# A change to a kernel

A Trainium2 kernel in raw Bass. Each change is traced through the code before it is run; then its result is given, and at the end why.

## The inputs

From the reference program:

~~~python
D_MODEL = 1024
BATCH = 1
SEQ = 256
DEPTH = 2
POOL_WINDOWS = (2, 4, 8, 16)
POOL_WIDTH = 512
POOL_GROUP = POOL_WIDTH // len(POOL_WINDOWS)
N_HEADS = 8
HEAD_DIM = 64
ATTN_WIDTH = N_HEADS * HEAD_DIM
MOBA_BLOCK = 256
MOBA_TOP_K = 3
Q_CHUNK = 64
ROPE_THETA = 10000.0
N_BRANCH = 2
IN_WIDTH = POOL_WIDTH + 3 * ATTN_WIDTH + N_BRANCH * D_MODEL
D_FF = 2816
EPS = 1e-6
NEG = -1e30
GRID_W = 64
NA_HEADS = 8
NA_HEAD_DIM = 64
NA_WIN_ROWS = 8
NA_WIN_COLS = 16
NA_W = NA_HEADS * NA_HEAD_DIM
RET_HEADS = 4
RET_QK_DIM = 128
RET_V_DIM = 256
RET_CHUNK = 128
RET_QK_W = RET_HEADS * RET_QK_DIM
RET_V_W = RET_HEADS * RET_V_DIM
ROPE_BASE = 10000.0
IN_SIZES = (NA_W, NA_W, NA_W, RET_QK_W, RET_QK_W, RET_V_W, RET_V_W, D_MODEL, D_MODEL)
IN_SPLITS = tuple(int(s) for s in np.cumsum(IN_SIZES)[:-1])
D_IN = int(sum(IN_SIZES))
CONV_W = 3
PLE_DIM = 256
LN_EPS = 1e-5
GN_EPS = 1e-6
DEEPNORM_ALPHA = (2.0 * DEPTH) ** 0.25
DEEPNORM_BETA = (8.0 * DEPTH) ** -0.25
def setup_inputs(seed=0):
    out = dict(first_inputs(seed))
    for name, value in second_inputs(seed + 1).items():
        if name != "x":
            out[name + "_2"] = value
    return out
def setup_inputs(seed=0):
    import zlib
    import numpy as np
    out = dict(_drawn_inputs(seed))
    spreads = {}
    factors = {'q_norm': 4.513,
     'k_norm': 4.336,
     'na_rpb_2': 59.161,
     'ret_decay_f_2': 24.512,
     'ret_decay_b_2': 24.624,
     'w_branch_a_2': 2.713,
     'conv_b_2': 8.0}
    for name, (base, spread) in spreads.items():
        noise = np.random.default_rng([zlib.crc32(name.encode()), seed]).standard_normal(out[name].shape)
        drawn = base * np.exp(spread * noise) if base else spread * noise
        out[name] = __import__('jax').numpy.asarray(drawn.astype(out[name].dtype))
    for name, factor in factors.items():
        out[name] = (out[name] * factor).astype(out[name].dtype)
    return out
~~~

## The kernel

This version passes the check below. Parts that the changes do not touch are left out, as marked.

~~~python
from contextlib import ExitStack
import numpy as np
import concourse.bass as bass
from concourse import mybir
F32 = mybir.dt.float32
F32R = mybir.dt.float32r
ACT = mybir.ActivationFunctionType
ALU = mybir.AluOpType
P = 128
T = 256
D = 1024
DT = D // P
TT = T // P
DEPTH = 2
D_FF = 2816
PAIRS = D_FF // T
HEADS, HEAD_DIM = 8, 64
HALVES = HEADS // 2
WINDOWS = (2, 4, 8, 16)
POOL_EDGE = max(WINDOWS)
RET_HEADS, RET_QK, RET_V = 4, 128, 256
GRID_W, NA_ROWS, NA_COLS = 64, 8, 16
# ... lines 23 to 34 left out
FFN_CHUNKS = 3 * PAIRS
MIX1 = 24
MIX2 = 42
CHUNKS = (2 * FFN_CHUNKS + MIX1, MIX2 + FFN_CHUNKS)
# ... lines 39 to 41 left out
C_FFN1, C_MIX, C_FFN2, C_GATE, C_SCALE, C_Q, C_K = 0, 8, 16, 24, 40, 44, 45
COLS1 = 46
FT = 2 * D_FF // P
C_G1, C_B1, C_G2, C_B2, C_TAP, C_CONVB = 0, 8, 16, 24, 32, 32 + 3 * FT
C_LF = C_CONVB + FT
C_LB = C_LF + RET_HEADS
COLS2 = C_LB + RET_HEADS
# ... lines 49 to 57 left out
    def __init__(self, sem, hybrid, second=0, setup=0, between=0):
        self.sem = sem
        self.per = (hybrid, second)
        self.before = (setup, setup + DEPTH * hybrid + between)
class Place:
    def __init__(self, kind, layer):
        self.kind, self.layer = kind, layer
    def at(self, signal, n):
        return self.layer * signal.per[self.kind] + (signal.before[self.kind] + n)
    def uses(self, c, turn=0):
        return self.layer * USES[self.kind] + (self.kind * DEPTH * USES[0] + c // SLOTS) + turn
# ... lines 69 to 77 left out
def hybrid_and_neighbourhood_kernel(nc, xT, stream, cols1, cols2, pool_w, pT, rpb, consts, out):
    ctx = ExitStack()
    with ctx:
        def sb(name, shape, dt=F32):
            return ctx.enter_context(nc.sbuf_tensor(name, shape, dt))
        def sem(name):
            return ctx.enter_context(nc.semaphore(name))
        def signal(name, hybrid, second=0, setup=0, between=0):
            return Signal(sem(name), hybrid, second, setup, between)
# ... lines 87 to 95 left out
        br_hi, br_lo = br_parts[:, 0, :, :], br_parts[:, 1, :, :]
        hid_hi = sb("hid_hi", [P, 2, T], F32R)
        hid_lo = sb("hid_lo", [P, 2, T], F32R)
        ple_hi = sb("ple_hi", [P, 2, T], F32R)
        ple_lo = sb("ple_lo", [P, 2, T], F32R)
        konst = sb("konst", [P, CONSTS])
        col1 = sb("col1", [P, DEPTH + 1, COLS1])
        col2 = sb("col2", [P, DEPTH, COLS2])
        cur = sb("cur", [P, COLS2])
        gain1 = sb("gain1", [P, DT])
        small = sb("small", [P, 8])
        eps6, eps5, minus_half, floor0 = small[:, 0:1], small[:, 1:2], small[:, 2:3], small[:, 7:8]
        decay = sb("decay", [P, 4, DEPTH * 2 * RET_HEADS])
# ... lines 109 to 114 stand in the diff
        stat = sb("stat", [P, 2, 8])
        group = sb("group", [P, 2, TT, 12])
        soft = sb("soft", [P, 2, TT, T])
# ... lines 118 to 126 left out
        work = area0
# ... lines 128 to 146 left out
        ple_out = area3
# ... lines 148 to 151 left out
        z_pairs = area5[:, 0:2, :]
        decays = area5[:, :, :].rearrange("p (h m) t -> p h (m t)", h=RET_HEADS)
        banks = [ctx.enter_context(nc.psum_tensor(f"bank{b}", [P, 2, T], F32)) for b in range(4)]
        gate_two = ctx.enter_context(nc.psum_tensor("gate_two", [P, 2, 2, T], F32))
        up_two = ctx.enter_context(nc.psum_tensor("up_two", [P, 2, 2, T], F32))
# ... lines 157 to 163 stand in the diff
        mean_of = konst[:, K_MEAN:K_MEAN + P]
        head_mean = konst[:, K_HEAD:K_HEAD + P:HEAD_DIM]
        def table(k):
            return konst[:, k:k + T].unsqueeze(1).broadcast_to([P, 2, T])
# ... lines 168 to 177 left out
        col1_in, col2_in = sem("col1_in"), sem("col2_in")
        matrices_in, konst_in = sem("matrices_in"), sem("konst_in")
        small_set = sem("small_set")
        out_done = sem("out_done")
        decay_step, decay_scal = sem("decay_step"), sem("decay_scal")
        cur_ready = signal("cur_ready", 1, 1)
        x_ready = signal("x_ready", 3 * HALVES, setup=HALVES)
        gain_ready = signal("gain_ready", 1, setup=1)
        xg_hi = signal("xg_hi", 3 * DT, setup=DT)
        xg_ready = signal("xg_ready", 3 * DT, setup=DT)
        sq_ready = signal("sq_ready", 3 * HALVES, setup=HALVES)
        sq_sum = signal("sq_sum", 3 * (HALVES - 1))
# ... lines 190 to 212 left out
        mix_evac = signal("mix_evac", 16, 32)
# ... lines 214 to 249 left out
        xs_hi = signal("xs_hi", 0, 2 * DT, between=DT)
        xs_ready = signal("xs_ready", 0, 2 * DT, between=DT)
# ... lines 252 to 272 left out
        base_ready = signal("base_ready", 0, 4)
# ... lines 274 to 284 stand in the diff
        block = ctx.enter_context(nc.Block())
        @block.sync
        def _(sp):
            sp.dma_start(col1[:, :, :].rearrange("p l c -> p (l c)"), cols1).then_inc(col1_in, 16)
# ... lines 289 to 306 left out
        def _(pool):
# ... lines 308 to 316 left out
            def power(out, base):
                return pool.tensor_tensor(out, base, minus_half.unsqueeze(1).broadcast_to([P, *base.shape[1:]])
                                          if len(base.shape) > 2 else minus_half.broadcast_to([P, TT]), ALU.pow)
            def rest(out, whole, upper):
                return pool.tensor_tensor(out, whole, upper.bitcast(F32), ALU.subtract)
            def norm(here, n):
                pool.wait_ge(ms_ready.sem, here.at(ms_ready, n + 1))
                power(rs[:, :], ms[:, :]).then_inc(rs_ready.sem, 1)
                for k in range(DT):
                    pool.wait_ge(xn_hi.sem, here.at(xn_hi, DT * n + k + 1))
                    rest(in_lo[:, k, :], work_of[n][:, k, :], in_hi[:, k, :]).then_inc(xn_ready.sem, 1)
            def merged_lower(here, merged, upper, lower):
                for j in range(HALVES):
                    pool.wait_ge(merged_hi.sem, here.at(merged_hi, j + 1))
# ... lines 331 to 347 stand in the diff
                    pool.wait_ge(sq_ready.sem, here.at(sq_ready, HALVES * (n - 1) + j + 1))
# ... lines 349 to 355 stand in the diff
                sum_squares(here, 1)
                norm(here, 1)
                for p in range(HALVES):
                    pool.wait_ge(qk_var_ready.sem, here.at(qk_var_ready, p + 1))
                    power(qk_rs[:, :, 4 * p:4 * p + 4], qk_var[:, :, 4 * p:4 * p + 4]).then_inc(qk_rs_ready.sem, 1)
# ... lines 361 to 387 left out
            def load_tables(l, n):
                pool.dma_start(area4[:, :], rpb[bass.ds(l, 1)].rearrange("a p n -> (a p) n")).then_inc(bias_in, 16)
                pool.dma_start(flat(ple_in[:, :, :]), pT[bass.ds(l, 1)].rearrange("a p n -> (a p) n")
                               ).then_inc(ple_in_sem, 16)
                pool.wait_ge(bias_in, n * 16)
                masks = window.unsqueeze(1).broadcast_to([P, HEADS * ROW_STEPS, GRID_W])
                rows = area4[:, :].rearrange("p (m c) -> p m c", c=GRID_W)
# ... lines 395 to 401 stand in the diff
                for h in range(RET_HEADS):
                    pool.tensor_tensor(decays[:, h, :], later, cur[:, C_LF + h:C_LF + h + 1].broadcast_to([P, TT * T]),
                                       ALU.mult).then_inc(dist_step.sem, 1)
                    pool.tensor_tensor(backward[:, h, :], earlier, cur[:, C_LB + h:C_LB + h + 1].broadcast_to([P, TT * T]),
                                       ALU.mult).then_inc(dist_step.sem, 1)
# ... lines 407 to 421 left out
                rest(ple_lo[:, :, :], ple_in[:, :, :], ple_hi[:, :, :]).then_inc(ple_split.sem, 1)
                merged_lower(here, merged2, br_hi, br_lo)
# ... lines 424 to 432 stand in the diff
            def split_hi(s, uses):
                act.wait_ge(raw_full[s], (uses + 1) * 16)
                act.activation(w_hi[:, s, :], raw[:, s, :], ACT.Copy).then_inc(hi_ready[s], 1)
            def chunk_done(here, c, turn=0):
                act.wait_ge(w_used[c % SLOTS], here.uses(c, turn) + 1)
            def split_after(here, c, turn=0):
                split_hi(c % SLOTS, here.uses(c, turn) + 1)
            def squares(n, j):
                act.activation(work_of[n][:, 2 * j:2 * j + 2, :], x[:, 2 * j:2 * j + 2, :], ACT.Square
                               ).then_inc(sq_ready.sem, 1)
            def norm_input(here, n, gains, pairs):
                if n in (0, 3):
                    act.wait_ge(gain_ready.sem, here.at(gain_ready, n // 3))
                for j in pairs:
                    act.wait_ge(x_ready.sem, here.at(x_ready, HALVES * (n - 1) + j + 1))
                    for k in (2 * j, 2 * j + 1):
                        act.activation(br_hi[:, k, :], x[:, k, :], ACT.Copy, scale=gains[:, k:k + 1]).then_inc(xg_hi.sem, 1)
                    if n:
                        squares(n, j)
# ... lines 452 to 465 left out
            def ffn(here, c0, f):
                final = c0 + FFN_CHUNKS - 1
                def step(kind, i, c, turn):
                    if c != final:
                        chunk_done(here, c, turn)
                    if c == c0:
                        norm_mean(here, 2 * f)
                        lower_half(glu_a, gate_two).then_inc(gate_part.sem, 1)
                        split_after(here, c, turn)
                        act.wait_ge(gate_scaled.sem, here.at(gate_scaled, 2 * f + 1))
                        act.activation(glu_a, glu_a, ACT.Silu).then_inc(gate_act.sem, 1)
                        norm_upper(here, 2 * f)
                        return
                    if kind == "A":
                        lower_half(glu_a, gate_two).then_inc(gate_part.sem, 1)
                        act.wait_ge(gate_sum.sem, here.at(gate_sum, i + (f * PAIRS + 1)))
                        act.activation(glu_a, glu_a, ACT.Silu).then_inc(gate_act.sem, 1)
                    if kind == "B":
                        lower_half(glu_b, up_two).then_inc(up_part.sem, 1)
                    if c == c0 + 1:
                        hidden_upper(here, f * PAIRS)
                    if c == final - 2:
                        hidden_upper(here, f * PAIRS + PAIRS - 1, att_hi)
                    if kind == "D" and c < final - 1:
                        hidden_upper(here, i + (f * PAIRS + 1))
                    if c != final:
                        split_after(here, c, turn)
                ffn_walk(act, c0, step)
# ... lines 494 to 515 left out
            def attention_out(here, j):
                act.wait_ge(pv_done.sem, here.at(pv_done, 2 * j + 2))
                act.activation(att_hi[:, j, :], banks[7][:, j % 2, :], ACT.Copy).then_inc(att_hi_ready.sem, 1)
            def merged_upper(here, merged, upper, j):
                act.wait_ge(merged_ready.sem, here.at(merged_ready, j + 1))
                act.activation(upper[:, 2 * j:2 * j + 2, :], merged[:, 2 * j:2 * j + 2, :], ACT.Copy
                               ).then_inc(merged_hi.sem, 1)
            norm_input(Place(0, 0), 0, gain1, range(HALVES))
            split_hi(0, 0)
            for j in range(HALVES):
# ... lines 526 to 532 stand in the diff
                norm_input(here, 1, cur[:, C_MIX:C_MIX + DT], range(HALVES))
                split_hi(2, here.uses(FFN_CHUNKS + 2))
                for m in range(MIX1):
                    c = FFN_CHUNKS + m
# ... lines 537 to 540 left out
                    if m < 4:
                        col = C_Q if m < 2 else C_K
# ... lines 543 to 599 left out
                    if m in (3, 4):
# ... lines 601 to 604 left out
                        act.activation(k_cols[:, :, :].rearrange("p a (h d) -> p a h d", d=HEAD_DIM),
                                       qk_rs[:, :, 4 * p:4 * p + 4].unsqueeze(3).broadcast_to([P, TT, 4, HEAD_DIM]), ACT.Copy
                                       ).then_inc(k_cols_ready.sem, 1)
                split_hi(2, here.uses(FFN_CHUNKS + MIX1 + 2))
                ffn(here, FFN_CHUNKS + MIX1, 1)
                norm_input(here, 3, gain1, range(HALVES))
            act.wait_ge(col2_in, 16)
            last = col2[:, :, C_LF:COLS2]
            steps = [decay[:, n, :].rearrange("p (l c) -> p l c", l=DEPTH) for n in range(4)]
            act.activation(steps[0], last, ACT.Abs).then_inc(decay_scal, 1)
            act.wait_ge(decay_scal, 1)
# ... lines 616 to 639 stand in the diff
                    if m < 4:
                        act.activation(qk[:, 2 * m:2 * m + 2, :], bank[:, :, :], ACT.Copy,
                                       scale=HEAD_DIM ** -0.5 if m < 2 else 1.0).then_inc(mix_evac.sem, 1)
                    elif m < 6:
                        act.activation(v_tok[:, :, (m - 4) * T:(m - 3) * T], bank[:, :, :], ACT.Copy
                                       ).then_inc(mix_evac.sem, 1)
                    elif m < 10:
                        two = ret_qk[:, 2 * (m - 6):2 * (m - 5), :]
# ... lines 648 to 694 left out
                    elif m == 31:
                        merged_upper(here, merged2, br_hi, m - 28)
                        split_after(here, m)
                    elif m == 35:
# ... lines 699 to 715 stand in the diff
                    final = c == CHUNKS[1] - 1
                    if c < CHUNKS[1] - 2:
                        chunk_done(here, c, turn)
                    if kind == "A":
                        lower_half(up_gate, gate_two).then_inc(gate_part.sem, 1)
                        act.wait_ge(gate_sum.sem, here.at(gate_sum, i + 1))
                        for a in range(2):
                            mid = cur[:, bass.ds(i * 2 + (C_TAP + FT + a), 1)]
                            add = cur[:, bass.ds(i * 2 + (C_CONVB + a), 1)]
                            e = act.activation(glu_a[:, a, :], up_gate[:, a, :], ACT.Identity, bias=add, scale=mid)
                        e.then_inc(gate_act.sem, 1)
                    if kind == "B":
# ... lines 728 to 731 left out
                        for a in range(2):
                            mid = cur[:, bass.ds(i * 2 + (C_TAP + FT + FT // 2 + a), 1)]
                            add = cur[:, bass.ds(i * 2 + (C_CONVB + FT // 2 + a), 1)]
# ... lines 735 to 737 left out
                        act.activation(glu_a, glu_a, ACT.Gelu_apprx_tanh).then_inc(gelu_ready.sem, 1)
# ... lines 739 to 757 stand in the diff
                dve.wait_ge(hi_ready[s], uses + 1)
                dve.tensor_tensor(w_lo[:, s, :], raw[:, s, :], w_hi[:, s, :].bitcast(F32), ALU.subtract
                                  ).then_inc(lo_ready[s], 1)
            def chunk_done(here, c, turn=0):
                dve.wait_ge(w_used[c % SLOTS], here.uses(c, turn) + 1)
            def split_after(here, c, turn=0):
                split_lo(c % SLOTS, here.uses(c, turn) + 1)
            def rest(out, whole, upper):
                return dve.tensor_tensor(out, whole, upper.bitcast(F32), ALU.subtract)
            def xg_lower(here, n, gains, pairs):
                for k in range(2 * pairs[0], 2 * pairs[-1] + 2):
                    dve.wait_ge(xg_hi.sem, here.at(xg_hi, DT * (n - 1) + k + 1))
                    dve.scalar_tensor_tensor(out=br_lo[:, k, :], in0=x[:, k, :], scalar=gains[:, k:k + 1],
                                             in1=br_hi[:, k, :].bitcast(F32), op0=ALU.mult, op1=ALU.subtract
                                             ).then_inc(xg_ready.sem, 1)
# ... lines 773 to 864 left out
            def turn_pairs(here, n, two, cos, sin):
# ... lines 866 to 868 left out
                dve.tensor_tensor(turned, turned, table(sin), ALU.mult).then_inc(qk_sin.sem, 1)
                dve.tensor_tensor(two, two, table(cos), ALU.mult).then_inc(qk_cos.sem, 1)
                dve.wait_ge(qk_sin.sem, here.at(qk_sin, n + 1))
                dve.wait_ge(qk_cos.sem, here.at(qk_cos, n + 1))
                dve.tensor_tensor(two, two, turned, ALU.add).then_inc(qk_ready.sem, 1)
            dve.sem_inc(xs_hi.sem, DT)
            dve.sem_inc(xs_ready.sem, DT)
            def next_gains(l):
                dve.tensor_copy(gain1[:, :], col1[:, bass.ds(l, 1), C_FFN1:C_FFN1 + DT].rearrange("p a c -> p (a c)")
                                ).then_inc(gain_ready.sem, 1)
            dve.wait_ge(col1_in, 16)
            next_gains(0)
            dve.wait_ge(gain_ready.sem, 1)
            for j in range(HALVES):
                dve.wait_ge(x_in[j], 16)
                dve.sem_inc(x_ready.sem, 1)
# ... lines 885 to 891 stand in the diff
                dve.wait_ge(cur_ready.sem, here.at(cur_ready, 1))
                split_lo(2, here.uses(2))
                ffn(here, 0, 0, gain1, 1, cur[:, C_MIX:C_MIX + DT])
                next_gains(layer + 1)
                dve.wait_ge(gain_ready.sem, here.at(gain_ready, 1))
                split_lo(2, here.uses(FFN_CHUNKS + 2))
                for m in range(MIX1):
                    c = FFN_CHUNKS + m
                    chunk_done(here, c)
# ... lines 901 to 909 left out
                    if 3 <= m < 7:
                        p = m - 3
                        two = qk[:, 2 * p:2 * p + 2, :]
# ... lines 913 to 951 left out
                    if m >= 20:
                        j = m - 20
                        two = x[:, 2 * j:2 * j + 2, :]
                        dve.tensor_tensor(two, two, banks[j][:, :, :], ALU.add).then_inc(x_ready.sem, 1)
                        if j >= 1:
                            xg_lower(here, 2, cur[:, C_FFN2:C_FFN2 + DT], [j - 1])
                    if 0 < m < MIX1 - 2:
                        split_after(here, c)
                xg_lower(here, 2, cur[:, C_FFN2:C_FFN2 + DT], [HALVES - 1])
                split_after(here, FFN_CHUNKS + MIX1 - 2)
                split_lo(2, here.uses(FFN_CHUNKS + MIX1 + 2))
                ffn(here, FFN_CHUNKS + MIX1, 1, cur[:, C_FFN2:C_FFN2 + DT], 3, gain1)
            steps = [decay[:, n, :].rearrange("p (l c) -> p l c", l=DEPTH) for n in range(4)]
            last = col2[:, :, C_LF:COLS2]
            dve.wait_ge(decay_scal, 3)
            dve.tensor_scalar(steps[3], last, 0.0, None, ALU.min).then_inc(decay_step, 1)
            dve.wait_ge(decay_step, 1)
            dve.tensor_tensor(last[:, :, 0:RET_HEADS], steps[3][:, :, 0:RET_HEADS], steps[2][:, :, 0:RET_HEADS],
                              ALU.subtract).then_inc(decay_step, 1)
# ... lines 971 to 977 stand in the diff
                                ).then_inc(cur_ready.sem, 1)
                dve.wait_ge(cur_ready.sem, here.at(cur_ready, 1))
# ... lines 980 to 992 stand in the diff
# ... lines 993 to 1043 left out
                    if 28 <= m < 32:
# ... lines 1045 to 1048 left out
                        dve.tensor_tensor(part, part, banks[j % 2][:, :, :], ALU.mult).then_inc(branch_evac.sem, 1)
# ... lines 1050 to 1052 left out
                    if 32 <= m < 36:
# ... lines 1054 to 1059 stand in the diff
                        dve.wait_ge(mix_evac.sem, here.at(mix_evac, 29 + j))
                        dve.tensor_tensor(flat(two), flat(two), ple_gate[:, j % 2, :], ALU.mult).then_inc(ple_mul.sem, 1)
# ... lines 1062 to 1068 left out
                    if m == 35:
# ... lines 1070 to 1077 stand in the diff
                    for a in range(2):
                        w = cur[:, bass.ds(i * 2 + (first + a), 1)]
# ... lines 1080 to 1088 left out
                def step(kind, i, c, turn):
# ... lines 1090 to 1098 left out
                    if kind == "B":
# ... lines 1100 to 1108 left out
                        dve.tensor_tensor(hidden, glu_a, glu_b, ALU.mult).then_inc(prod_ready.sem, 1)
                        if c == MIX2 + 1:
                            hidden_lower(here, 0)
                        if c == CHUNKS[1] - 3:
# ... lines 1113 to 1119 stand in the diff
                        for j in range(HALVES):
                            if j < HALVES - 1:
                                dve.wait_ge(acc_done.sem, here.at(acc_done, j + 1))
                            else:
# ... lines 1124 to 1138 stand in the diff
                pe.wait_ge(lo_ready[c % SLOTS], here.uses(c, turn) + 1)
# ... lines 1140 to 1143 left out
            def features(c, outs, hi, lo, tiles, k_first=None, fresh=True, stop=True, tile_done=None):
                s, width = c % SLOTS, len(outs) * P
                def one(f, k):
                    at = k * width + f * P
                    return product(outs[f], w_hi[:, s, at:at + P], w_lo[:, s, at:at + P], hi[:, k, :], lo[:, k, :],
                                   start=fresh and k == 0 and f % 2 == 0, stop=stop and k == tiles - 1)
                if k_first is not None:
                    for k in range(tiles):
                        k_first(k)
                        for f in range(len(outs)):
                            e = one(f, k)
                else:
                    for f in range(len(outs)):
                        for k in range(tiles):
                            e = one(f, k)
                        if tile_done and f < len(outs) - 1:
                            tile_done(f, e)
                return e.then_inc(w_used[s], 1)
# ... lines 1162 to 1194 left out
            def spread_factor(out):
                return spread(out, lambda a: rs[:, a:a + 1].broadcast_to([P, P]))
# ... lines 1197 to 1205 left out
            def ffn(here, c0, f, start, parts):
                def step(kind, i, c, turn):
                    take(here, c, turn)
                    if kind == "D":
                        pe.wait_ge(hid_ready.sem, here.at(hid_ready, i + (f * PAIRS + 1)))
                        if c == c0 + FFN_CHUNKS - 1:
                            ffn_final(here, c, f)
                        else:
                            features(c, acc, hid_hi, hid_lo, 2, fresh=c == c0 + 4, stop=False)
                    elif not (c0 <= c < c0 + 3 and start(c)):
                        if kind == "A":
                            pe.wait_ge(gate_sum.sem, here.at(gate_sum, i + f * PAIRS))
                        else:
                            pe.wait_ge(up_sum.sem, here.at(up_sum, i + f * PAIRS))
                        halves(c, gate_two if kind == "A" else up_two, parts)
                ffn_walk(pe, c0, step)
# ... lines 1222 to 1243 left out
            def weigh_values(here, j, keys):
# ... lines 1245 to 1248 left out
                for k in range(TT):
                    n = P * sum(k * P < keys[a] for a in range(TT))
                    for half in range(2):
                        rows = slice(HEAD_DIM * half, HEAD_DIM * (half + 1))
                        h = 2 * j + half
                        e = pe.matmul(banks[7][rows, j % 2, T - n:T], v_tok[:, k, h * HEAD_DIM:(h + 1) * HEAD_DIM],
                                      flat(softT[:, half, :, :])[:, at:at + n], start=k == 0, stop=k == TT - 1,
                                      skip_group_check=True)
                        if k == TT - 1:
# ... lines 1258 to 1264 stand in the diff
                        pe.wait_ge(xn_ready.sem, here.at(xn_ready, DT * n + k + 1))
# ... lines 1266 to 1296 left out
                for m in range(MIX1):
# ... lines 1298 to 1353 left out
                    if m % 2 == 1 and 0 <= (m - 7) // 2 < HALVES:
# ... lines 1355 to 1361 stand in the diff
                    for f in range(2):
                        pe.matmul(banks[6][:, 0, :], mean_of, z_pairs[:, f, :], start=f == 0, stop=False)
                    pe.wait_ge(z_ready.sem, here.at(z_ready, HALVES * (n + 1)))
                    for f in (DT - 2, DT - 1):
                        e = pe.matmul(banks[6][:, 0, :], mean_of, x[:, f, :], start=False, stop=f == DT - 1)
# ... lines 1367 to 1380 stand in the diff
                            pe.wait_ge(xg_ready.sem, xg_ready.before[1] - DT + k + 1)
                        pe.wait_ge(xs_ready.sem, here.at(xs_ready, DT * n + k + 1))
                    return wait
                for m in range(MIX2):
# ... lines 1385 to 1420 left out
                    elif m in (36, 37):
                        at = 4 if m == 36 else 2
                        outs = two(banks[at]) + two(banks[at + 1])
                        if m == 36:
# ... lines 1425 to 1431 stand in the diff
                        features(m, two(bank), br_hi, br_lo, DT)
# ... lines 1433 to 1448 left out
                    if 0 <= m - 16 < RET_HEADS:
# ... lines 1450 to 1453 left out
                        for a in range(TT):
                            for k in range(TT):
                                e = pe.matmul(banks[h % 2][:, a, :], softT[:, h % 2, k, a * P:(a + 1) * P],
                                              ret_v[:, k, h * RET_V:(h + 1) * RET_V], start=k == 0, stop=k == TT - 1,
                                              skip_group_check=True)
# ... lines 1459 to 1468 left out
                def up_start(c):
                    if c < MIX2 + 2:
                        pe.wait_ge(mix_evac.sem, here.at(mix_evac, 30 if c == MIX2 else 32))
                        halves(c, gate_two if c == MIX2 else up_two, br_parts)
                    return c < MIX2 + 2
# ... lines 1474 to 1480 stand in the diff
    k = np.zeros((P, CONSTS), f32)
# ... lines 1482 to 1502 left out
    col = p % GRID_W
# ... lines 1504 to 1518 left out
        at = i * T + (D_FF if kind == "B" else 0)
# ... lines 1520 to 1590 left out
~~~

## The check

Each version is built for the chip and then run in the instruction-level simulator with its race detector on. The run must end, and the outputs must be finite and agree with the reference within bounds. A version can fail by a data race, a semaphore race, a deadlock, NaN or inf, wrong values, a read of memory that it has not written, or a refusal by the build. The simulator fills memory that was never written with NaN and refuses most reads of bytes that still belong to an earlier tile. The race detector takes semaphore waits and drains, with what follows from them, as order. Queue order serves between TensorE's matmuls and transposes, except in the row-tile case below; on another engine it does not order a compute instruction's write after an earlier compute instruction's read, whatever the distance. It also counts as data races, when nothing orders them, two engines on one PSUM bank and 32-partition quadrant, reads included; two matmuls from different row tiles of one tiling mode into one bank and quadrant; and two Pool instructions in which different Q7 cores both read or both write the same 16 partitions, the cores being counted from each operand's start partition. A wait on an engine's compute instruction covers its earlier compute instructions. Most reads of SBUF or PSUM bytes last written under another tensor's name are refused, padding included.

## Change 1, to the kernel above

~~~diff
--- before.py
+++ after.py
@@ -109,6 +109,7 @@
         ms = sb("ms", [P, TT])
         rs = sb("rs", [P, TT])
         floor = sb("floor", [P, TT])
+        rstd_ln = sb("rstd_ln", [P, T])
         qk_var = sb("qk_var", [P, TT, 2 * HEADS])
         qk_rs = sb("qk_rs", [P, TT, 2 * HEADS])
         k_cols = sb("k_cols", [P, TT, 2 * P])
@@ -157,7 +158,7 @@
         banks += [gate_two[:, 0, :, :], gate_two[:, 1, :, :], up_two[:, 0, :, :], up_two[:, 1, :, :]]
         means = [banks[b][:, 0, :] for b in (3, 6, 3)]
         rstd_norms = [banks[b][:, 1, :] for b in (3, 6, 3)]
-        rstd_ln = banks[7][:, 1, :]
+        var_ln = banks[7][:, 0, :]
         def flat(ap):
             return ap.rearrange("p a t -> p (a t)")
         ident = konst[:, K_IDENT:K_IDENT + P]
@@ -274,11 +275,10 @@
         z_ready = signal("z_ready", 0, 2 * HALVES)
         z_sum = signal("z_sum", 0, 4)
         mu_ready = signal("mu_ready", 0, 2)
-        c_ready = signal("c_ready", 0, 2 * DT)
-        c_sq = signal("c_sq", 0, 2 * DT)
+        c_ready = signal("c_ready", 0, 2 * HALVES)
+        c_sq = signal("c_sq", 0, 2 * HALVES)
         var_ready = signal("var_ready", 0, 2)
         ln_var = signal("ln_var", 0, 2)
-        ln_rs = signal("ln_rs", 0, 2)
         ln_rstd = signal("ln_rstd", 0, 2)
         ln_scaled = signal("ln_scaled", 0, 2 * DT)
         x_new = signal("x_new", 0, 2 * DT)
@@ -331,17 +331,9 @@
                     rest(lower[:, 2 * j:2 * j + 2, :], merged[:, 2 * j:2 * j + 2, :], upper[:, 2 * j:2 * j + 2, :]
                          ).then_inc(merged_lo.sem, 1)
             def layer_norm(here, n):
-                for j in (1, 2):
-                    pool.wait_ge(z_ready.sem, here.at(z_ready, HALVES * n + j + 1))
-                    if j == 2:
-                        pool.wait_ge(z_sum.sem, here.at(z_sum, 2 * n + 1))
-                    pool.tensor_tensor(z_pairs, x[:, 0:2, :] if j == 1 else z_pairs, x[:, 2 * j:2 * j + 2, :], ALU.add
-                                       ).then_inc(z_sum.sem, 1)
                 pool.wait_ge(ln_var.sem, here.at(ln_var, n + 1))
-                power(rs[:, :], ms[:, :]).then_inc(ln_rs.sem, 1)
-                for k in range(DT):
-                    pool.wait_ge(xs_hi.sem, here.at(xs_hi, DT * n + k + 1))
-                    rest(br_lo[:, k, :], x[:, k, :], br_hi[:, k, :]).then_inc(xs_ready.sem, 1)
+                pool.tensor_tensor(rstd_ln[:, :], rstd_ln[:, :], minus_half.broadcast_to([P, T]), ALU.pow
+                                   ).then_inc(ln_rstd.sem, 1)
             def sum_squares(here, n):
                 first = work_of[n][:, 0:2, :]
                 for j in range(1, HALVES):
@@ -349,7 +341,7 @@
                     if j >= 2:
                         pool.wait_ge(sq_sum.sem, here.at(sq_sum, (HALVES - 1) * n + j - 1))
                     pool.tensor_tensor(first, first, work_of[n][:, 2 * j:2 * j + 2, :], ALU.add).then_inc(sq_sum.sem, 1)
-            with pool.Fori(0, DEPTH) as layer:
+            for layer in range(DEPTH):
                 here = Place(0, layer)
                 sum_squares(here, 0)
                 norm(here, 0)
@@ -395,7 +387,7 @@
                 pool.tensor_tensor(rows, rows, masks, ALU.add).then_inc(bias_ready.sem, 1)
             pool.wait_ge(pool_y.sem, DEPTH)
             load_tables(0, 1)
-            with pool.Fori(0, DEPTH) as layer:
+            for layer in range(DEPTH):
                 here = Place(1, layer)
                 pool.wait_ge(xs_ready.sem, here.at(xs_ready, 0))
                 pool.wait_ge(cur_ready.sem, here.at(cur_ready, 1))
@@ -424,9 +416,8 @@
                 pool.wait_ge(ret_ready.sem, here.at(ret_ready, RET_HEADS))
                 pool.wait_ge(ple_split.sem, here.at(ple_split, 1))
                 layer_norm(here, 0)
-                with pool.If(layer < DEPTH - 1):
-                    following = nc.s_assert_within(layer + 1, 1, DEPTH - 1, skip_runtime_bounds_check_because="the If bounds it")
-                    load_tables(following, layer + 2)
+                if layer < DEPTH - 1:
+                    load_tables(layer + 1, layer + 2)
                 layer_norm(here, 1)
         @block.scalar
         def _(act):
@@ -526,7 +517,7 @@
                 squares(0, j)
             split_hi(1, 0)
             act.wait_ge(small_set, SMALL)
-            with act.Fori(0, DEPTH) as layer:
+            for layer in range(DEPTH):
                 here = Place(0, layer)
                 split_hi(2, here.uses(2))
                 ffn(here, 0, 0)
@@ -616,24 +607,28 @@
             act.activation(steps[1], steps[0], ACT.Exp, scale=-1.0).then_inc(decay_scal, 1)
             act.wait_ge(decay_scal, 2)
             act.activation(steps[2], steps[1], ACT.Ln, bias=1.0).then_inc(decay_scal, 1)
-            with act.Fori(0, DEPTH) as layer:
+            for layer in range(DEPTH):
                 here = Place(1, layer)
                 act.wait_ge(xs_ready.sem, here.at(xs_ready, 0))
                 split_hi(2, here.uses(2))
-                def layer_norm(n, col_b, spare=lambda: None):
+                def variance(n):
                     act.wait_ge(var_ready.sem, here.at(var_ready, n + 1))
-                    act.activation(ms[:, :], banks[7][:, 0, 0:TT], ACT.Identity, bias=eps5).then_inc(ln_var.sem, 1)
-                    spare()
+                    act.activation(rstd_ln[:, :], var_ln, ACT.Identity, bias=eps5).then_inc(ln_var.sem, 1)
+                def shifted_upper(n, col_b):
+                    for k in range(DT):
+                        act.wait_ge(ln_scaled.sem, here.at(ln_scaled, DT * n + k + 1))
+                        act.activation(br_hi[:, k, :], work[:, k, :], ACT.Identity,
+                                       bias=cur[:, col_b + k:col_b + k + 1]).then_inc(xs_hi.sem, 1)
+                def shifted(n, col_b):
                     for k in range(DT):
                         act.wait_ge(ln_scaled.sem, here.at(ln_scaled, DT * n + k + 1))
                         act.activation(x[:, k, :], work[:, k, :], ACT.Identity, bias=cur[:, col_b + k:col_b + k + 1]
                                        ).then_inc(x_new.sem, 1)
-                        act.activation(br_hi[:, k, :], work[:, k, :], ACT.Identity,
-                                       bias=cur[:, col_b + k:col_b + k + 1]).then_inc(xs_hi.sem, 1)
                 def centred_squares(n):
-                    for k in range(DT):
-                        act.wait_ge(c_ready.sem, here.at(c_ready, DT * n + k + 1))
-                        act.activation(work[:, k, :], x[:, k, :], ACT.Square).then_inc(c_sq.sem, 1)
+                    for j in range(HALVES):
+                        act.wait_ge(c_ready.sem, here.at(c_ready, HALVES * n + j + 1))
+                        act.activation(work[:, 2 * j:2 * j + 2, :], x[:, 2 * j:2 * j + 2, :], ACT.Square
+                                       ).then_inc(c_sq.sem, 1)
                 for m in range(MIX2):
                     chunk_done(here, m)
                     bank = banks[4 + m % 2 if m < 38 else m - 34]
@@ -699,17 +694,18 @@
                         split_after(here, m)
                         centred_squares(0)
                     elif m == 36:
-                        def ple_first():
-                            for a in range(2):
-                                e = act.activation(ple_out[:, 2 * a:2 * a + 2, :], banks[4 + a][:, :, :], ACT.Copy)
-                            e.then_inc(mix_evac.sem, 1)
-                            split_after(here, m)
-                        layer_norm(0, C_B1, ple_first)
+                        split_after(here, m)
+                        for a in range(2):
+                            e = act.activation(ple_out[:, 2 * a:2 * a + 2, :], banks[4 + a][:, :, :], ACT.Copy)
+                        e.then_inc(mix_evac.sem, 1)
+                        variance(0)
+                        shifted_upper(0, C_B1)
                     elif m == 37:
                         for a in range(2):
                             e = act.activation(ple_out[:, 4 + 2 * a:6 + 2 * a, :], banks[2 + a][:, :, :], ACT.Copy)
                         e.then_inc(mix_evac.sem, 1)
                         split_after(here, m)
+                        shifted(0, C_B1)
                     elif not 0 <= m - 18 < RET_HEADS:
                         split_after(here, m)
                 def step(kind, i, c, turn):
@@ -739,19 +735,25 @@
                         if c == MIX2 + 1:
                             hidden_upper(here, 0)
                         if c == CHUNKS[1] - 3:
+                            if layer < DEPTH - 1:
+                                split_after(here, c, turn)
                             hidden_upper(here, PAIRS - 1, att_hi)
                     if kind == "D" and c < CHUNKS[1] - 2:
                         hidden_upper(here, i + 1)
-                    if c in (CHUNKS[1] - 3, CHUNKS[1] - 2):
-                        with act.If(layer < DEPTH - 1):
-                            if c == CHUNKS[1] - 2:
-                                chunk_done(here, c, turn)
+                    if c == CHUNKS[1] - 3:
+                        pass
+                    elif c == CHUNKS[1] - 2:
+                        if layer < DEPTH - 1:
+                            chunk_done(here, c, turn)
                             split_after(here, c, turn)
                     elif not final:
                         split_after(here, c, turn)
                 ffn_walk(act, MIX2, step)
                 centred_squares(1)
-                layer_norm(1, C_B2)
+                variance(1)
+                if layer < DEPTH - 1:
+                    shifted_upper(1, C_B2)
+                shifted(1, C_B2)
         @block.vector
         def _(dve):
             def split_lo(s, uses):
@@ -885,7 +887,7 @@
                 xg_lower(Place(0, 0), 0, gain1, [j])
             for s in range(2):
                 split_lo(s, 0)
-            with dve.Fori(0, DEPTH) as layer:
+            for layer in range(DEPTH):
                 here = Place(0, layer)
                 dve.tensor_copy(cur[:, 0:COLS1], col1[:, bass.ds(layer, 1), :].rearrange("p a c -> p (a c)")
                                 ).then_inc(cur_ready.sem, 1)
@@ -971,7 +973,7 @@
             dve.tensor_tensor(last[:, :, RET_HEADS:], steps[2][:, :, RET_HEADS:], steps[3][:, :, RET_HEADS:],
                               ALU.subtract).then_inc(decay_step, 1)
             dve.wait_ge(decay_step, 3)
-            with dve.Fori(0, DEPTH) as layer:
+            for layer in range(DEPTH):
                 here = Place(1, layer)
                 dve.wait_ge(xs_hi.sem, here.at(xs_hi, 0))
                 dve.tensor_copy(cur[:, 0:COLS2], col2[:, bass.ds(layer, 1), :].rearrange("p a c -> p (a c)")
@@ -980,13 +982,32 @@
                 split_lo(2, here.uses(2))
                 def centred(n):
                     dve.wait_ge(mu_ready.sem, here.at(mu_ready, n + 1))
-                    for k in range(DT):
-                        dve.tensor_tensor(x[:, k, :], x[:, k, :], banks[6][:, 0, :], ALU.subtract).then_inc(c_ready.sem, 1)
-                def layer_norm(n, col):
+                    mu = banks[6][:, 0:1, :].broadcast_to([P, 2, T])
+                    for j in range(HALVES):
+                        two = x[:, 2 * j:2 * j + 2, :]
+                        dve.tensor_tensor(two, two, mu, ALU.subtract).then_inc(c_ready.sem, 1)
+                def pair_sum(n, j):
+                    dve.wait_ge(z_ready.sem, here.at(z_ready, HALVES * n + j + 1))
+                    if j == 2:
+                        dve.wait_ge(z_sum.sem, here.at(z_sum, 2 * n + 1))
+                    dve.tensor_tensor(z_pairs, x[:, 0:2, :] if j == 1 else z_pairs, x[:, 2 * j:2 * j + 2, :], ALU.add
+                                      ).then_inc(z_sum.sem, 1)
+                def layer_norm(n, col, col_b, lower=True):
+                    def shifted_lower(k):
+                        dve.wait_ge(xs_hi.sem, here.at(xs_hi, DT * n + k + 1))
+                        dve.scalar_tensor_tensor(out=br_lo[:, k, :], in0=work[:, k, :],
+                                                 scalar=cur[:, col_b + k:col_b + k + 1],
+                                                 in1=br_hi[:, k, :].bitcast(F32), op0=ALU.add, op1=ALU.subtract
+                                                 ).then_inc(xs_ready.sem, 1)
                     dve.wait_ge(ln_rstd.sem, here.at(ln_rstd, n + 1))
                     for k in range(DT):
                         dve.scalar_tensor_tensor(out=work[:, k, :], in0=x[:, k, :], scalar=cur[:, col + k:col + k + 1],
-                                                 in1=rstd_ln, op0=ALU.mult, op1=ALU.mult).then_inc(ln_scaled.sem, 1)
+                                                 in1=rstd_ln[:, :], op0=ALU.mult, op1=ALU.mult
+                                                 ).then_inc(ln_scaled.sem, 1)
+                        if lower and k >= 1:
+                            shifted_lower(k - 1)
+                    if lower:
+                        shifted_lower(DT - 1)
                 for m in range(MIX2):
                     chunk_done(here, m)
                     if 0 <= m - 5 < HEADS:
@@ -1054,6 +1075,8 @@
                         two = x[:, 2 * (m - 32):2 * (m - 31), :]
                         dve.scalar_tensor_tensor(out=two, in0=two, scalar=ALPHA, in1=banks[m - 32][:, :, :], op0=ALU.mult,
                                                  op1=ALU.add).then_inc(z_ready.sem, 1)
+                        if m in (33, 34):
+                            pair_sum(0, m - 32)
                     if m >= 38:
                         j = m - 38
                         two = ple_out[:, 2 * j:2 * j + 2, :]
@@ -1070,8 +1093,8 @@
                         centred(0)
                         split_after(here, m)
                     elif m == 36:
-                        layer_norm(0, C_G1)
                         split_after(here, m)
+                        layer_norm(0, C_G1, C_B1)
                     elif not 0 <= m - 16 < RET_HEADS:
                         split_after(here, m)
                 def taps(out, bank, i, first, left, done, n):
@@ -1113,7 +1136,7 @@
                             hidden_lower(here, PAIRS - 1, att_hi, att_lo)
                     if kind == "D" and c < CHUNKS[1] - 2:
                         hidden_lower(here, i + 1)
-                    if c < CHUNKS[1] - 3:
+                    if c < CHUNKS[1] - 3 or c == CHUNKS[1] - 3 and layer < DEPTH - 1:
                         split_after(here, c, turn)
                     elif final:
                         dve.wait_ge(base_ready.sem, here.at(base_ready, 4))
@@ -1124,15 +1147,14 @@
                                 chunk_done(here, c)
                             two = x[:, 2 * j:2 * j + 2, :]
                             dve.tensor_tensor(two, two, banks[j][:, :, :], ALU.add).then_inc(z_ready.sem, 1)
+                            if j in (1, 2):
+                                pair_sum(1, j)
                 ffn_walk(dve, MIX2, step)
                 centred(1)
-                with dve.If(layer < DEPTH - 1):
-                    chunk_done(here, CHUNKS[1] - 3)
-                    split_after(here, CHUNKS[1] - 3)
-                layer_norm(1, C_G2)
-                with dve.If(layer < DEPTH - 1):
+                if layer < DEPTH - 1:
                     chunk_done(here, CHUNKS[1] - 2)
                     split_after(here, CHUNKS[1] - 2)
+                layer_norm(1, C_G2, C_B2, layer < DEPTH - 1)
         @block.tensor
         def _(pe):
             def take(here, c, turn=0):
@@ -1258,7 +1280,7 @@
                             e.then_inc(pv_done.sem, 1)
                     at += n
             pe.wait_ge(matrices_in, 16)
-            with pe.Fori(0, DEPTH) as layer:
+            for layer in range(DEPTH):
                 here = Place(0, layer)
                 def normed(n):
                     def wait(k):
@@ -1355,7 +1377,7 @@
                         pe.wait_ge(k_normed.sem, here.at(k_normed, 2))
                         scores(here, (m - 7) // 2, CAUSAL_KEYS)
                 ffn(here, FFN_CHUNKS + MIX1, 1, norm_start(2, FFN_CHUNKS + MIX1), in_parts)
-            with pe.Fori(0, DEPTH) as layer:
+            for layer in range(DEPTH):
                 here = Place(1, layer)
                 def mean(n):
                     pe.wait_ge(z_sum.sem, here.at(z_sum, 2 * n + 2))
@@ -1367,14 +1389,9 @@
                     e.then_inc(mu_ready.sem, 1)
                 def variance(n):
                     for f in range(DT):
-                        pe.wait_ge(c_sq.sem, here.at(c_sq, DT * n + f + 1))
-                        for a in range(TT):
-                            e = pe.matmul(banks[7][:, 0, a:a + 1], work[:, f, a * P:(a + 1) * P], mean_of[:, 0:1],
-                                          start=f == 0 and a == 0, stop=f == DT - 1, skip_group_check=True)
+                        pe.wait_ge(c_sq.sem, here.at(c_sq, HALVES * n + f // 2 + 1))
+                        e = pe.matmul(var_ln, mean_of, work[:, f, :], start=f == 0, stop=f == DT - 1)
                     e.then_inc(var_ready.sem, 1)
-                def ln_factor(n):
-                    pe.wait_ge(ln_rs.sem, here.at(ln_rs, n + 1))
-                    spread_factor(rstd_ln).then_inc(ln_rstd.sem, 1)
                 def settled(n):
                     def wait(k):
                         if n < 0:
@@ -1425,7 +1442,7 @@
                             features(m, outs, ple_hi, ple_lo, 2)
                             variance(0)
                         else:
-                            features(m, outs, ple_hi, ple_lo, 2, k_first=lambda k: ln_factor(0) if k == 1 else None)
+                            features(m, outs, ple_hi, ple_lo, 2)
                     elif m == 38:
                         features(m, two(bank), br_hi, br_lo, DT, k_first=settled(0))
                     else:
@@ -1474,7 +1491,6 @@
                 ffn(here, MIX2, 0, up_start, br_parts)
                 mean(1)
                 variance(1)
-                ln_factor(1)
     return nc
 def _constants():
     f32 = np.float32
~~~

### Trace

1. The diff, in order.
- SBUF gains `rstd_ln` [P, T] F32, 1 KiB per partition. The bank-7 name `rstd_ln` goes, and `var_ln = banks[7][:, 0, :]` arrives.
- `c_ready` and `c_sq` shrink to `2 * HALVES` per layer; `ln_rs` is removed.
- Pool `layer_norm`: the z sums, the [P, TT] power and the `br_lo` remainder go. One pow on `rstd_ln` now increments `ln_rstd`.
- The layer `Fori` and `If` forms on Pool, ACT, DVE and PE become Python `for` and `if`.
- ACT: `variance`, `shifted_upper` (writes `br_hi`, increments `xs_hi`) and `shifted` (writes `x`, increments `x_new`) are separate. At n = 1, `shifted_upper` runs in full before `shifted`. Squares go by pairs.
- ACT m = 36 and 37 are reordered, and the split for chunk 72 moves.
- DVE: `centred` goes by pairs, `pair_sum` writes `z_pairs`, and `layer_norm` also writes `br_lo` and increments `xs_ready`. Tail splits move.
- PE: `variance` is one [P, T] group into bank 7; `ln_factor` is removed.

2. Does the new variance compute the same thing? `pe.matmul(var_ln, mean_of, work[:, f, :], start=f == 0, stop=f == DT - 1)` has a [128, 128] stationary operand and 256 fp32 output columns, which fit in one bank. Each output row holds the weighted sum over partitions and f. The old form took column `mean_of[:, 0:1]`; `mean_of` already served for mu over all rows. The result is the variance in every partition, so no spreading is needed. One start at f = 0 clears the bank's bits once. It closes.

3. Counts for pairs. `HALVES * n + f // 2 + 1`: n = 0 gives 1,1,2,2,3,3,4,4; n = 1 gives 5 to 8. ACT waits on `HALVES * n + j + 1` and increments once per pair, as does `centred`. The per-layer total is 8 = `2 * HALVES`. These agree.

4. The `rstd_ln` chain. ACT writes it after `var_ready` and increments `ln_var`. Pool waits on `ln_var`, does pow in place and increments `ln_rstd`. DVE waits on `ln_rstd` and reads it. The ACT write for n = 1 follows `var_ready` from PE, which follows `c_sq` of n = 1, which follows `c_ready` from DVE, issued after the n = 0 reads on DVE. A wait on an engine's compute instruction covers its earlier compute instructions, so the overwrite is ordered. The operand is in SBUF, which GpSimd needs: the Trainium skill's PSUM page gives GpSimd no PSUM access.

5. Bank 7 at n = 0. PE writes it in m = 36 and ACT reads it in `variance(0)`. PE's next write there is m = 41 (`banks[m-34]`), after m = 38 waited through `settled(0)` on `xs_ready`. That comes from DVE after `ln_rstd`, from Pool after `ln_var`, so the ACT read is finished. Bank 6 with mu is covered by the same chain. Closed.

6. Can the ACT/DVE interleave at n = 0 deadlock? DVE issues scale k = 0, scale k = 1, then `shifted_lower(0)`, which waits for `xs_hi` 0. ACT produces that after `ln_scaled` 0 alone. In the middle, scale 4 precedes a wait for upper 3, which needs only scale 3. At the end, `shifted_lower(7)` needs scale 7, already issued. Both engines do `split_after(here, 36)` before this exchange, and PE waits on the `xs_ready` of n = 0 only at m = 38. No cycle.

7. `work` at n = 0: ACT `shifted` reads it at m = 37, and DVE `shifted_lower` reads it too. The next writer is `centred_squares(1)`, behind `c_ready` of n = 1. DVE issues that after its own reads. For ACT's own reads, the link would be a DVE wait on a later ACT instruction before z is rebuilt; some of those lines are left out. Not decided here.

8. `z_pairs` by DVE: j = 1 waits on `z_ready` 4n + 2, and j = 2 waits on 4n + 3 and `z_sum` 2n + 1, the in-place read. PE `mean` waits on `z_sum` 2n + 2. Counts are 1, 2 then 3, 4. Pool's earlier wait on `ret_ready` for this area is no longer in front of the write. The readers of `decays` are in left-out lines, so this too stays undecided.

9. `cur` at the layer boundary. Who reads it late? ACT at n = 1 of layer 0 runs
`if layer < DEPTH - 1: shifted_upper(1, C_B2)` and then `shifted(1, C_B2)`. Both take `bias=cur[:, col_b + k:col_b + k + 1]`, columns 24 to 31. Only the first increments `xs_hi`; the second increments `x_new`.
The next writer is DVE at the top of layer 1: `dve.wait_ge(xs_hi.sem, here.at(xs_hi, 0))`, then `dve.tensor_copy(cur[:, 0:COLS2], col2[...])`.
Values: `xs_hi` has per = 16 and before = 8, so `at` = 16 + 8 + 0 = 24. Increments: `dve.sem_inc(xs_hi.sem, DT)` gives 8, `shifted_upper(0)` brings 16 and `shifted_upper(1)` brings 24. The wait is met at the last upper instruction, before the eight `shifted` instructions, which follow it on ACT.

10. Does anything else order DVE behind those eight reads? After `layer_norm(1, C_G2, C_B2, True)`, whose last wait is `xs_hi` at 16 + 8 = 24, DVE's body ends. The preceding `chunk_done(here, CHUNKS[1] - 2)` waits on PE's weight use, and `ln_rstd` comes from Pool; neither follows `shifted(1)`. Between the loop head and the copy only the `xs_hi` wait stands, and those lines are all printed. A wait on an ACT compute instruction covers earlier ACT compute instructions, not later ones.
In the old order, `x_new` k came before `xs_hi` k in each trip, so `xs_hi` = 24 implied that all sixteen `cur` reads were done. Splitting the loop removed that implication. ACT reads `cur[:, 24:32]` while DVE overwrites it with layer 1's columns, and nothing orders the two.

11. Remaining places. The kind-0 to kind-1 handover of `cur` is unchanged. At layer 1, n = 1, `lower` is False and `shifted_upper` is skipped together, so no wait lacks its increment. The chunk-72 split on ACT follows `chunk_done`, since 72 < 73, and DVE's matches under the same condition. `bass.ds(layer, 1)` with an integer is plain; `next_gains(1)` and `next_gains(2)` stay in the `DEPTH + 1` rows. The broadcast `mu` is DVE's only PSUM input, within the PSUM page's limit of one.

12. Weighing. The arithmetic, counts and `rstd_ln` handover hold. Steps 7 and 8 hang on unseen lines and are only possible faults. The `cur` overwrite is fully printed and unordered on every schedule, at the layer 0 to layer 1 boundary of the second half. Values might survive if the timing is kind, but the race detector takes only waits as order here. The forecast is a data race between ACT's `shifted(1)` bias reads and DVE's `tensor_copy` into `cur`.

Verdict before the run: it fails with a data race (chance of passing: 4 in 100).

### Result

The version failed with a data race.

~~~text
RaceCondition: Single-core race (core 0)
WRITE(cur) without proper synchronization with prior op READ(cur) which is Activation instruction #966, but this WRITE is only synchronized with Activation instructions through #965.
Prior Instruction I-1928 : ACT Activation wait:S[ln_scaled]>=9 out=[dt.float32@x_set:[[2048, 128], [1, 256]]] in=[dt.float32@area0_set:[[2048, 128], [1, 256]], dt.float32@cur_set+24:[[216, 128], [1, 1]], 1, 0] func=ActivationFunctionType.Identity  update:S[x_new]++1
Current Instruction I-4150 : DVE TensorCopy wait:S[xs_hi]>=24 out=[dt.float32@cur_set:[[216, 128], [1, 216]]] in=[dt.float32@col2_set+216:[[432, 128], [1, 216]]]  update:S[cur_ready]++1
~~~

## Trying a fix

Steps 9 and 10 found it. The message's ACT #966, waiting on `ln_scaled` >= 9, is `shifted(1)` at k = 0 in layer 0; the `cur` copy waits on `xs_hi` >= 24, which reaches only #965. A repair must count `x_new`. ACT's own head wait on `xs_ready` has the same gap.

~~~diff
--- before.py
+++ after.py
@@ -611,4 +611,5 @@
                 here = Place(1, layer)
                 act.wait_ge(xs_ready.sem, here.at(xs_ready, 0))
+                act.wait_ge(x_new.sem, here.at(x_new, 0))
                 split_hi(2, here.uses(2))
                 def variance(n):
@@ -977,4 +978,5 @@
                 here = Place(1, layer)
                 dve.wait_ge(xs_hi.sem, here.at(xs_hi, 0))
+                dve.wait_ge(x_new.sem, here.at(x_new, 0))
                 dve.tensor_copy(cur[:, 0:COLS2], col2[:, bass.ds(layer, 1), :].rearrange("p a c -> p (a c)")
                                 ).then_inc(cur_ready.sem, 1)
~~~

At layer 1 both new waits ask for 16, and `shifted(0)` and `shifted(1)` give 8 each; at layer 0 they ask for 0. ACT reaches 16 without needing layer 1 of DVE, so no cycle arises. Pool inherits the order through `cur_ready`. The waits use no space and add no increment. What remains is a hidden fault in layer 1 or in the output store, whose lines are left out; layer 0's counterparts ran clean, which favours a pass. Chance of passing: 84 in 100.

The patched version failed with a data race.

~~~text
RaceCondition: Single-core race (core 0)
WRITE(cur) without proper synchronization with prior op READ(cur) which is DVE instruction #1121, but this WRITE is only synchronized with DVE instructions through #1120.
Prior Instruction I-4149 : DVE TensorScalarPtr wait:S[xs_hi]>=23 out=[dt.float32r@br_parts_set+3584:[[4096, 128], [1, 256]]] in=[dt.float32@area0_set+1536:[[2048, 128], [1, 256]], dt.float32@cur_set+30:[[216, 128], [1, 1]], dt.float32@br_parts_set+1536:[[4096, 128], [1, 256]]] op0=AluOpType.add reverse0=False op1=AluOpType.subtract reverse1=False apply_transpose=False is_tensor_scalar_addr=False is_scalar_tensor_tensor=True is_tensor_tensor_scan=False negate_second_output=False  update:S[xs_ready]++1
Current Instruction I-4154 : DVE TensorCopy wait:S[x_new]>=16 out=[dt.float32@cur_set:[[216, 128], [1, 216]]] in=[dt.float32@col2_set+216:[[432, 128], [1, 216]]]  update:S[cur_ready]++1
~~~

### A second try, on top of the first

The first fault is gone: the `tensor_copy` into `cur` now waits on `x_new` >= 16. The patch fell short, because the same copy also overwrites columns that DVE itself still reads. DVE #1121, waiting on `xs_hi` >= 23, is `shifted_lower(6)` of layer 0 at n = 1: 8 + 8 + 6 + 1 = 23, and `cur_set+30` is column 24 + 6. DVE's last three are scale 7, lower 6, lower 7. ACT's last `shifted` waits on `ln_scaled` 16, which is scale 7, #1120; hence "through #1120". Queue order does not order a DVE write after an earlier DVE read. The change set this off by giving DVE `shifted_lower`, which increments `xs_ready`. DVE must wait on its own count there: `here.at(xs_ready, 0)` is 24 in layer 1, the 8 of `sem_inc` plus 16, and covers both lowers.

~~~diff
--- before.py
+++ after.py
@@ -979,4 +979,5 @@
                 dve.wait_ge(xs_hi.sem, here.at(xs_hi, 0))
                 dve.wait_ge(x_new.sem, here.at(x_new, 0))
+                dve.wait_ge(xs_ready.sem, here.at(xs_ready, 0))
                 dve.tensor_copy(cur[:, 0:COLS2], col2[:, bass.ds(layer, 1), :].rearrange("p a c -> p (a c)")
                                 ).then_inc(cur_ready.sem, 1)
~~~

With `xs_ready` at 24 every DVE read of `cur` in layer 0 is done, and `x_new` at 16 covers those on ACT. At layer 0 the new wait asks for 8, which `sem_inc` has already given. The 24 needs only increments issued earlier on DVE, so it cannot deadlock, and later increments are issued after the wait. A reader of `cur` or `work` in a left-out line could still surface in layer 1, though layer 0 ran clean through the same body. Chance of passing: 86 in 100.

The patched version passed the check.

The run confirms that the data races on `cur` are gone; the patched version was not run on a chip. The patch cures both and keeps the split loops. DVE's old `xs_hi` wait is now redundant. ACT's head wait was never tested alone, so the need for it is not proven. "A repair must count `x_new`" and "DVE must wait on its own count" are too strict: the check takes drains as order too, and issuing each `x_new` activation ahead of its `xs_hi` activation again would also order ACT's reads. The first try's "What remains is a hidden fault in layer 1 or in the output store" was wrong: what remained was in printed lines, between layer 0's `shifted_lower` and the `tensor_copy` at the head of layer 1.

## Why change 1 failed

By the check's statement, a wait on an engine's compute instruction covers its earlier compute instructions; the later ones stay open. Before the change each `x_new` activation stood ahead of its `xs_hi` activation, so the wait at the layer's head covered all of ACT's reads of `cur`.

The second fault rests on the check's other rule, that queue order off TensorE does not order a write after an earlier read. Before the change Pool made the `br_lo` remainder, without `cur`. DVE's last reads of `cur` were then the scale instructions, and ACT waited for each of these through `ln_scaled` before it incremented `xs_hi`.

A chip is at risk too from the first fault. The Trainium skill's architecture page says engines run in parallel and unsynchronized access to the same memory is a real hazard. Here ACT could take layer 1's shifts for layer 0.

The trace in hindsight. The forecast was right, by the right cause. Step 9 decided it, and step 10 closed the other routes for ACT's reads. Neither step looked at DVE's own late reads in `shifted_lower`, which the first try's run then showed.

Steps 7 and 8 rested on left-out lines. The patched version passed without a line for either in layer 0, so the check found no race in the reuse of `work` or of `z_pairs` there. For layer 1, ACT's added head wait also orders its reads of `work`, and no run shows whether that was needed.

To carry over. When a loop that increments two semaphores is split in two, take each wait on the semaphore that now finishes first and list which reads and writes of a reused buffer it used to cover. Here the copy at the next layer's head relied on `xs_hi` for reads that moved behind it. When work moves to another engine, list its new reads as well, those of the engine that later overwrites the buffer included.
